# A change to a kernel

A Trainium2 kernel in Tile. Each change is traced through the code before it is run; then its result is given, and at the end why.

## The inputs

From the reference program:

~~~python
D_MODEL = 2048
BATCH = 1
SEQ = 512
DEPTH = 2
D_MIX = D_MODEL
CONV_W = D_MIX // 4
CONV_K = 3
SB_HEADS = 8
SB_HD = 128
SB_W = SB_HEADS * SB_HD
SB_BLOCK = 128
GLA_HEADS = 4
GLA_W = D_MIX - CONV_W - SB_W
GLA_DV = GLA_W // GLA_HEADS
GLA_DK = GLA_DV // 2
GLA_LR = 16
GLA_TAU = 16.0
GLA_CHUNK = 64
EPS = 1e-6
IN_SPLITS = (CONV_W,) * 4 + (SB_W,) * 4 + (GLA_HEADS * GLA_DK,) * 2 + (GLA_W,) * 2 + (GLA_LR,)
N_IN = sum(IN_SPLITS)
kernel_name = "hybrid_conv_stickbreak_gla_parallel"
_drawn_inputs = setup_inputs
def setup_inputs(seed: int = 0) -> dict:
    key = jax.random.key(seed)
    ks = jax.random.split(key, 12)
    f32 = jnp.float32
    n = lambda k, shape: jax.random.normal(k, shape, f32)
    x = n(ks[0], (BATCH, SEQ, D_MODEL))
    norm_g = 1.0 + 0.02 * n(ks[1], (DEPTH, D_MODEL))
    w_in = n(ks[2], (DEPTH, D_MODEL, N_IN)) * D_MODEL ** -0.5
    conv_w = n(ks[3], (DEPTH, CONV_K, CONV_W)) * CONV_K ** -0.5
    conv_b = 0.02 * n(ks[4], (DEPTH, CONV_W))
    sb_qn_g = 1.0 + 0.02 * n(ks[5], (DEPTH, SB_HD))
    sb_kn_g = 1.0 + 0.02 * n(ks[6], (DEPTH, SB_HD))
    gla_w_up = n(ks[7], (DEPTH, GLA_LR, GLA_HEADS * GLA_DK)) * GLA_LR ** -0.5
    gla_b_up = 0.02 * n(ks[8], (DEPTH, GLA_HEADS * GLA_DK))
    gla_on_g = 1.0 + 0.02 * n(ks[9], (DEPTH, GLA_DV))
    w_out = n(ks[10], (DEPTH, D_MIX, D_MODEL)) * (D_MIX ** -0.5) * 0.5
    return {"x": x, "norm_g": norm_g, "w_in": w_in, "conv_w": conv_w, "conv_b": conv_b,
            "sb_qn_g": sb_qn_g, "sb_kn_g": sb_kn_g, "gla_w_up": gla_w_up, "gla_b_up": gla_b_up,
            "gla_on_g": gla_on_g, "w_out": w_out}
def setup_inputs(seed=0):
    import zlib
    import numpy as np
    out = dict(_drawn_inputs(seed))
    spreads = {}
    factors = {'norm_g': 4.135,
     'conv_b': 26.472,
     'sb_qn_g': 35.278,
     'sb_kn_g': 35.661,
     'gla_b_up': 63.602,
     'gla_on_g': 64.0}
    for name, (base, spread) in spreads.items():
        noise = np.random.default_rng([zlib.crc32(name.encode()), seed]).standard_normal(out[name].shape)
        drawn = base * np.exp(spread * noise) if base else spread * noise
        out[name] = __import__('jax').numpy.asarray(drawn.astype(out[name].dtype))
    for name, factor in factors.items():
        out[name] = (out[name] * factor).astype(out[name].dtype)
    return out
~~~

## The kernel

This version passes the check below. Parts that the changes do not touch are left out, as marked.

~~~python
import concourse.bass as bass
import concourse.tile as tile
from concourse import bass_isa, mybir
from concourse._compat import with_exitstack
F32 = mybir.dt.float32
F16 = mybir.dt.float16
BF16 = mybir.dt.bfloat16
I32 = mybir.dt.int32
U8 = mybir.dt.uint8
AF = mybir.ActivationFunctionType
ALU = mybir.AluOpType
AX = mybir.AxisListType
LNEXP = "natural_log_exp_and_others"
PSUM = bass.MemoryType.PSUM
DRAM = bass.MemoryType.DRAM
P = 128
EPS = 1e-6
TAU = 16.0
XBITS = 7.0
RED = bass_isa.ReduceOp
CV_H, CV_B, CV_C, CV_G = 0, 512, 1024, 1536
SB_Q, SB_K, SB_V, SB_G = 2048, 3072, 4096, 5120
GL_Q, GL_K, GL_V, GL_G, GL_LR = 6144, 6400, 6656, 7168, 7680
QUICK = ((3, 4, 6), (3, 4, 5, 6))
QUICK_IN = ("conv c 1", "gla gate 1", "conv g 1") + tuple(f"{n} {j}" for n in "gqk" for j in range(4))
AHEAD = (8, 17, 21)
TWICE = ("wm", "wgm", "wq", "ws", "wp", "vu", "bm", "bsmix", "gsmix", "lr", "xr0", "xrm", "xrt", "xtot", "xrstd", "xrs", "qz")
CHUNKS = ((((3, 0), (2, 512)), (3, 2)), (((1, 0), (0, 256)), (1, 0)))
@with_exitstack
def hybrid_trunk(ctx, tc, x, norm_g, w_in, conv_w, conv_b, sb_qn_g, sb_kn_g,
                 gla_w_up, gla_b_up, gla_on_g, w_out, out):
    nc = tc.nc
    V, S, G, T = nc.vector, nc.scalar, nc.gpsimd, nc.tensor
    depth, D = norm_g.shape
    seq = x.shape[1]
    KT = D // P
    NT = seq // P
    HK = KT // 2
    GW = 256
    LR = 16
    GX = GW + LR
    NG = D // GW
    const = ctx.enter_context(tc.tile_pool(name="const", bufs=1))
    stage = ctx.enter_context(tc.tile_pool(name="stage", bufs=2))
    wpool = ctx.enter_context(tc.tile_pool(name="wpool", bufs=3))
    big = ctx.enter_context(tc.tile_pool(name="big", bufs=2))
    work = ctx.enter_context(tc.tile_pool(name="work", bufs=2))
    small = ctx.enter_context(tc.tile_pool(name="small", bufs=2))
    psp = ctx.enter_context(tc.tile_pool(name="psp", bufs=3, space=PSUM))
    psz = ctx.enter_context(tc.tile_pool(name="psz", bufs=2, space=PSUM))
    psm = ctx.enter_context(tc.tile_pool(name="psm", bufs=1, space=PSUM))
    dram = ctx.enter_context(tc.tile_pool(name="dram", bufs=1, space=DRAM))
    uid = [0]
    def nm(s):
        uid[0] += 1
        return f"{s}_{uid[0]}"
    def sm(n, tag, bufs=None):
        return small.tile([P, n], F32, tag=tag, name=nm(tag), bufs=bufs or 1 + (tag in TWICE))
    def wk(shape, tag, bufs=None, dt=F32):
        return work.tile(shape, dt, tag=tag, name=nm(tag), bufs=bufs)
    def newbig(tag, shape, dt, side):
        return big.tile(shape, dt, tag=f"big{side}", name=nm(tag))
    def bank(pool, tag):
        return pool.tile([P, 512], F32, tag=tag, name=nm("ps" + tag))
    def bank2():
        return psz.tile([P, 2, 512], F32, tag="z", name=nm("psz"))
    S.preload_act_table_set(LNEXP)
    xin = x.rearrange("b s d -> (b s) d")
    xs = dram.tile([seq, D], F32, tag="xs", name="xs")
    xt = [newbig("x", [P, 2, D], F32, 1) for _ in range(2)]
    def xload(t):
        nc.sync.dma_start(xt[t // 2][:, t % 2, :], xin[t * P:(t + 1) * P, :])
    grow = wk([4, D // 4], "e")
    nc.sync.dma_start(grow, norm_g[0].rearrange("(r c) -> r c", r=4))
    ngr = const.tile([P, depth, KT], F32, tag="ngr", name="ngr")
# ... lines 76 to 79 left out
    ones = const.tile([P, 1], F32, tag="ones", name="ones")
    V.memset(ones, 1.0)
    epst = const.tile([P, 1], F32, tag="epst", name="epst")
# ... lines 83 to 91 left out
    ident = const.tile([P, P], F32, tag="ident", name="ident")
    V.tensor_scalar(ident, colno, pno, None, ALU.is_equal)
    LEV = [64, 32, 16, 8, 4, 2, 1, 0]
    masks = const.tile([P, len(LEV), P], U8, tag="masks", name="masks")
    def make_masks():
        bits = wk([P, 2, P], "e", dt=I32)
        V.tensor_copy(bits[:, 0, :], colno)
        V.tensor_copy(bits[:, 1, :], pno.to_broadcast([P, P]))
        V.tensor_tensor(bits[:, 0, :], bits[:, 0, :], bits[:, 1, :], ALU.bitwise_xor)
        far = bits[:, 1, :].bitcast(F32)
        V.tensor_copy(far, bits[:, 0, :])
        V.tensor_scalar(bits[:, 1, :], bits[:, 1, :], 0x7F800000, None, ALU.bitwise_and)
        for li, h in enumerate(LEV):
            V.tensor_scalar(masks[:, li, :], far, float(h), None, ALU.is_equal)
    avg = const.tile([P, 1], F32, tag="avg", name="avg")
    G.memset(avg, 1.0 / P)
    HT = P // 2
    def gains(l):
        gb = [wk([P, D // 2], "g") for _ in range(2)]
        for h in range(2):
            S.dma_start(gb[h], norm_g[l, h * (D // 2):(h + 1) * (D // 2)].partition_broadcast(P))
        return gb
    NP = depth * (12 + 4 + 1 + 1 + 2 + 1)
# ... lines 115 to 129 left out
    par = const.tile([P, NP], F32, tag="par", name="par")
    def pcol(k, i):
        return par[:, base[k] + i:base[k] + i + 1]
    def allmax(src, n, tag):
        gm = sm(n, tag + "gm")
        G.partition_all_reduce(gm, src, P, RED.absmax)
        return gm
    def pow2(dst, m, lift, tag):
        c = sm(dst.shape[-1], tag + "pc")
        V.tensor_scalar(c, m, 2.0 ** -90, None, ALU.max)
        V.tensor_scalar(c.bitcast(I32), c.bitcast(I32), 0x7F800000, None, ALU.bitwise_and)
        V.tensor_scalar(dst, c, 2.0 ** lift, None, ALU.mult)
    tables = []
    def order(a, b):
        tc.add_manual_dep(a.ins, b.ins.name, mybir.DependencyInfo(
            mybir.DependencyClass.NoSync, mybir.DependencyReason.DATA), reason="order")
    def rsqrt(dst, src, scale, n, tag):
        r0 = sm(n, tag + "r0")
        ln = S.activation(r0, src, AF.Ln, scale=scale, bias=epst)
        if tables:
            order(ln, tables[-1])
        S.activation(r0, r0, AF.Exp, scale=-0.5)
        m = sm(n, tag + "rm")
        V.tensor_scalar(m, src, scale, EPS, ALU.mult, ALU.add)
        t = sm(n, tag + "rt")
        V.scalar_tensor_tensor(t, r0, -0.5, r0, ALU.mult, ALU.mult)
        V.tensor_tensor(t, t, m, ALU.mult)
        V.scalar_tensor_tensor(dst, t, 1.5, r0, ALU.add, ALU.mult)
    def rsqrt_bits(m, tag):
        n = m.shape[-1]
        r = sm(n, tag + "r0")
        V.tensor_scalar(r.bitcast(I32), m.bitcast(I32), -0.5, float(0x5F375A86), ALU.mult, ALU.add)
        t = sm(n, tag + "rt")
        for i in range(3):
            V.tensor_tensor(t, r, r, ALU.mult)
            V.scalar_tensor_tensor(t, t, -0.5, m, ALU.mult, ALU.mult)
            V.scalar_tensor_tensor(r, t, 1.5, r, ALU.add, ALU.mult)
        return r
    identb = const.tile([P, P], BF16, tag="identb", name="identb")
# ... lines 169 to 171 left out
    def gain_bits(i):
        S.activation(g3[:, i, :], grow, AF.Copy)
        if i < 2:
            V.tensor_tensor(grow, grow, g3[:, i, :], ALU.subtract)
    gps_ = [bank2(), bank2()]
    def spread(h):
        for a in range(2):
            r = 2 * h + a
            for i in range(3):
                T.matmul(gps_[h][:, a, :], identb[:4, r:r + 1].to_broadcast([4, P]), g3[:, i, :], start=i == 0,
                         stop=i == 2)
    def gain_copy(h):
        gb.append(wk([P, D // 2], "g"))
        S.activation(gb[h], gps_[h].rearrange("p a c -> p (a c)"), AF.Copy)
    xun = const.tile([P, depth], F32, tag="xun", name="xun")
    kg = const.tile([P, depth, P], F32, tag="kg", name="kg")
    zun = const.tile([P, depth], F32, tag="zun", name="zun")
    nzun = const.tile([P, depth], F32, tag="nzun", name="nzun")
    nbu = const.tile([P, depth, 2], F32, tag="nbu", name="nbu")
    onmax = const.tile([P, depth], F32, tag="onmax", name="onmax")
    gmx = sm(depth, "gmx")
    gain_bits(0)
    V.tensor_reduce(gmx, ngr, AX.X, ALU.max, apply_absolute_value=True)
# ... lines 195 to 205 left out
    xsc = const.tile([P, depth], F32, tag="xsc", name="xsc")
# ... lines 207 to 209 left out
    for lift in range(2):
        inoff.append(const.tile([P, depth], F32, tag=f"inoff{lift}", name=f"inoff{lift}"))
# ... lines 212 to 214 left out
    cmask = const.tile([P, P], BF16, tag="cmask", name="cmask")
    V.tensor_scalar(cmask, colno, pno, -1e30, ALU.is_ge, ALU.mult)
    heads = const.tile([P, 2], F16, tag="heads", name="heads")
    for h in range(2):
        V.tensor_scalar(heads[:, h:h + 1], pno, 63.5, None, ALU.is_gt if h else ALU.is_lt)
    def layer_consts():
# ... lines 221 to 223 left out
        for l in range(depth):
            V.tensor_reduce(onmax[:, l:l + 1], pcol("on", l), AX.X, ALU.max, apply_absolute_value=True)
            V.tensor_scalar(onmax[:, l:l + 1], onmax[:, l:l + 1], float(P) ** 0.5, None, ALU.mult)
            gq = sm(2, "kg")
            V.scalar_tensor_tensor(gq[:, 0:1], pcol("qn", l), float(P) ** -0.5, pcol("kn", l), ALU.mult, ALU.mult)
            V.tensor_scalar(gq[:, 1:2], allmax(gq[:, 0:1], 1, "k"), 2.0 ** -20, None, ALU.max)
            pow2(zun[:, l:l + 1], gq[:, 1:2], -20.0, "k")
            V.tensor_scalar(nzun[:, l:l + 1], zun[:, l:l + 1], -1.0, None, ALU.mult)
# ... lines 232 to 240 left out
    def spec(name, l, src, cols):
        if name in (QUICK[l] if src is w_out else QUICK_IN):
            quick.add(len(specs))
        specs.append((l, src, cols))
# ... lines 245 to 249 left out
        def conv(j):
            for n, c0 in (("h", CV_H), ("c", CV_C), ("g", CV_G), ("b", CV_B)):
                spec(f"conv {n} {j}", l, w_in, [(c0 + j * GW, GW)])
# ... lines 253 to 263 left out
    def junk(n):
        return wk([P, HK * GX], "junk", 1, dt=U8)[:, :n]
    def fetch(i):
# ... lines 267 to 269 left out
        whole[i] = stage.tile([P, KT, GW], F32, tag="st", name=nm("st"))
# ... lines 271 to 280 left out
    def wmax(i, h):
        if h == 0:
            peak[i] = sm(2 + (i in narrow), "wm")
        sq = S.activation(junk(HK * GW).rearrange("p (k n) -> p k n", k=HK), staged[i][h], AF.Square,
                          accum_out=peak[i][:, h:h + 1])
        if h and i in narrow:
            S.activation(junk(KT * LR).rearrange("p (k n) -> p k n", k=KT), narrow[i], AF.Square,
                         accum_out=peak[i][:, 2:3])
        return sq
    def wscale(i):
# ... lines 291 to 298 left out
        else:
# ... lines 300 to 302 left out
            for j, (a, b) in enumerate(((ones, pk[:, 0:1]), (ones, pk[:, 1:2]), (pk[:, 2:3], pk[:, 2:3]))):
                T.matmul(ps, a.to_broadcast([P, P]), b, start=j == 0, stop=j == 2)
            V.tensor_scalar(m, ps, 2.0 ** -120, None, ALU.max)
        V.tensor_scalar(m.bitcast(I32), m.bitcast(I32), 0x7F000000, 1, ALU.bitwise_and, ALU.logical_shift_right)
        lift = int(i in quick)
        sc = sm(1, "ws")
        V.tensor_scalar(sc.bitcast(I32), m.bitcast(I32), -1.0, float((204 - lift) << 23), ALU.mult, ALU.add)
        u = sm(1, "wu", bufs=6)
        V.tensor_scalar(u.bitcast(I32), m.bitcast(I32), (outoff[l] if src is w_out else inoff)[lift][:, l:l + 1],
                        None, ALU.add)
        loaded[i] = ([], u)
        scales[i] = sc
        return first
    def wpeak0(part):
        if part == 0:
            peak[0] = sm(3, "wm0")
        if part < 2:
            ks = slice(0, HK) if part == 0 else slice(HK // 2, HK)
            n = (ks.stop - ks.start) * GW
            S.activation(junk(n).rearrange("p (k n) -> p k n", n=GW), staged[0][part][:, ks, :GW], AF.Square,
                         accum_out=peak[0][:, part:part + 1])
        else:
            V.tensor_reduce(peak[0][:, 2:3], staged[0][1][:, :HK // 2, :GW], AX.XY, ALU.max,
                            apply_absolute_value=True)
    def whi0(h, q, eng):
        if q == 0:
            wh = wpool.tile([P, HK, GX], F16, tag="wh", name=nm("wh"))
            wl = wpool.tile([P, HK, GX], F16, tag="wl", name=nm("wl"))
            loaded[0][0].append((wh, wl))
        wh = loaded[0][0][h][0]
        ks = slice(q * (HK // 2), (q + 1) * (HK // 2))
        if eng is S:
            S.activation(wh[:, ks, :GW], staged[0][h][:, ks, :GW], AF.Copy, scale=scales[0])
        else:
            V.tensor_scalar(wh[:, ks, :GW], staged[0][h][:, ks, :GW], scales[0], None, ALU.mult)
    hooks, lastmm = [], [None]
    def whi(i, h):
        wh = wpool.tile([P, HK, GX], F16, tag="wh", name=nm("wh"))
        wl = wpool.tile([P, HK, GX], F16, tag="wl", name=nm("wl"))
        hi = S.activation(wh[:, :, :GW], staged[i][h], AF.Copy, scale=scales[i])
        if i in narrow:
            S.activation(wh[:, :, GW:], narrow[i][:, h * HK:(h + 1) * HK, :], AF.Copy, scale=scales[i])
        loaded[i][0].append((wh, wl))
    def wlo(i, h):
        wh, wl = loaded[i][0][h]
        V.scalar_tensor_tensor(wl[:, :, :GW], staged[i][h], scales[i], wh[:, :, :GW], ALU.mult, ALU.subtract)
        if i in narrow:
            V.scalar_tensor_tensor(wl[:, :, GW:], narrow[i][:, h * HK:(h + 1) * HK, :], scales[i], wh[:, :, GW:],
                                   ALU.mult, ALU.subtract)
    def squares(i, mm):
        with tc.high_priority():
            for h in range(2):
                a = wmax(i, h)
                if not h:
                    order(a, mm)
    def parts_of(i, mm):
        with tc.high_priority():
            order(wscale(i), mm)
            if i in quick:
                wsums(i)
                return
            for h in range(2):
                whi(i, h)
                wlo(i, h)
    def hook(mm):
        if hooks:
            hooks.pop(0)(mm)
    def wsums(i):
# ... lines 371 to 373 left out
        for _ in range(3):
            a = [wpool.tile([P, HK, GX], F16, tag=t, name=nm(t)).rearrange("p k c -> p (k c)") for t in ("wh", "wl")]
# ... lines 376 to 379 left out
        def split(b, n):
            h_, l_ = parts[n]
            hi = S.activation(h_, b, AF.Copy, scale=sc)
            V.scalar_tensor_tensor(l_, b, sc, h_, ALU.mult, ALU.subtract)
            return hi
        if specs[i][1] is w_out:
            split(b11, 0)
            V.tensor_tensor(b11, b11, b12, ALU.add)
# ... lines 388 to 397 left out
        G.dma_start(out=b12, in_=b11, accum_op=ALU.add)
# ... lines 399 to 408 left out
    def weights():
        i = cursor[0]
        cursor[0] += 1
        if i + 2 < len(specs):
            with tc.high_priority():
                fetch(i + 2)
        assert not hooks
        if i and i + 1 < len(specs):
            hooks.extend([lambda mm: squares(i + 1, mm), lambda mm: parts_of(i + 1, mm)])
        return loaded.pop(i)
# ... lines 419 to 426 left out
    def xnorm(l, t):
        tot = ssq[:, t, 0:1]
        if l:
            tot = sm(1, "xtot")
            V.tensor_reduce(tot, ssq[:, t, :3], AX.X, ALU.add)
        rstd = sm(1, "xrstd")
        rsqrt(rstd, tot, 1.0 / D, 1, "x")
        rs_ = sm(1, "xrs")
        V.tensor_tensor(rs_, rstd, xsc[:, l:l + 1], ALU.mult)
        xscale[t] = rs_
    def xgain(t, h):
        xv = xt[t // 2][:, t % 2, h * (D // 2):(h + 1) * (D // 2)]
        V.scalar_tensor_tensor(xv, xv, xscale[t], gb[h], ALU.mult, ALU.mult)
    xps = {}
    def xhigh(t, h, dst):
        xv = xt[t // 2][:, t % 2, :]
        xps[t, h] = ps = bank2().rearrange("p a (k c) -> p (a k) c", c=P)
        for i in range(HK):
            k = h * HK + i
            T.matmul(ps[:, i, :], xv[:, k * P:(k + 1) * P], ident, start=i % 4 == 0, stop=True, is_transpose=True,
                     skip_group_check=True)
        S.activation(dst[0][:, t, h * HK:(h + 1) * HK, :], ps, AF.Copy)
    def xlow(t, h, dst, on_pe):
        ps = xps.pop((t, h))
        xh, xl = (a[:, t, h * HK:(h + 1) * HK, :] for a in dst)
        if not on_pe:
            V.tensor_tensor(xl, ps, xh, ALU.subtract)
            return
        for i in range(0, HK, 4):
            T.matmul(ps[:, i:i + 4, :], negi, xh[:, i:i + 4, :], start=False, stop=True, skip_group_check=True)
        S.activation(xl, ps, AF.Copy)
    def xprep(l, t, dst):
# ... lines 459 to 471 left out
    def halves(tag, side):
        return [newbig(tag, [P, NT, KT, P], F16, side) for _ in range(2)]
    mix = halves("x", 0)
    mixd = [dram.tile([P, 2 * NT, KT, P], F16, tag=f"mixd{l}", name=f"mixd{l}") for l in range(depth)]
    def xsquare(t):
        S.activation(junk(D), xt[t // 2][:, t % 2, :], AF.Square, accum_out=ssq[:, t, 0:1])
# ... lines 478 to 529 left out
    for l in range(depth):
        last = l == depth - 1
        xh, xl = mix
        def project_cols():
            w, u = weights()
            ps = [bank(psp, "p") for _ in range(2)]
            for h in range(2):
                wh, wl = w[h]
                for c, o in enumerate(ps):
                    cs = slice(c * P, (c + 1) * P)
                    for kk in range(HK):
                        k = h * HK + kk
# ... lines 542 to 545 left out
                        mm = T.matmul(o, wl[:, kk, cs], xh[:, :, k, :], start=False, stop=en)
                        if not h and not c and kk in (0, HK - 1):
                            hook(mm)
            lastmm[0] = mm
            return ps, u
        def tok_mm(o, ah, al, w, t, k, n, st_, en):
            wh, wl = w[k // HK]
            kk = k % HK
            T.matmul(o, ah[:, t, k, :], wh[:, kk, :n], start=st_, stop=False, skip_group_check=True)
            T.matmul(o, ah[:, t, k, :], wl[:, kk, :n], start=False, stop=False, skip_group_check=True)
            return T.matmul(o, al[:, t, k, :], wh[:, kk, :n], start=False, stop=en, skip_group_check=True)
        def project_toks(ah, al, late=()):
            w, u = weights()
            ps = [bank(psp, "p") for _ in range(2)]
            rounds = [[k for k in range(h * HK, (h + 1) * HK) if k not in late] for h in range(2)] + [list(late)]
            lastk = [q for q in rounds if q][-1][-1]
            for ks in rounds:
                for t in range(NT):
                    o = ps[t // 2][:, (t % 2) * GW:(t % 2 + 1) * GW]
                    for k in ks:
                        mm = tok_mm(o, ah, al, w, t, k, GW, k == 0 and t % 2 == 0, k == lastk)
                        if not t and k == 0 or t == 1 and k == rounds[0][-1]:
                            hook(mm)
            return ps, u
        def sums_of(src, parts, room):
            def do(f, *a):
                steps.append(f(*a))
            for t in range(2):
                (h11, h12), (h21, h22), (l11, l12), (l21, l22) = (
                    (a[:, q, 0::2, :], a[:, q, 1::2, :]) for a in src for q in (t, t + 2))
                def put(n, a):
                    hi, lo = (p_[:, t] for p_ in parts[n])
                    S.activation(hi, a, AF.Copy)
                    do(V.tensor_tensor, lo, a, hi, ALU.subtract)
                e, g, f = room(t)
                do(V.tensor_tensor, f, h22, l22, ALU.add)
# ... lines 582 to 593 left out
        def msums():
            parts = [[wk([P, 2, HK, P], tag, bufs, F16) for _ in range(2)] for tag, bufs in
                     (("zw", None), ("v", None), ("th", 2))]
            parts.append([wk([P, 2, HK, P], tag, 1, F16) for tag in ("raw", "qp")])
            if last:
                free = [a[:, n] for a in [newbig("x", [P, 4, HK, P], F32, 1) for _ in range(2)] for n in range(3)]
                return sums_of(mix, parts, lambda t: free[3 * t:3 * t + 3])
            return sums_of(mix, parts, lambda t: [wk([P, HK, P], tag) for tag in ("g", "g", "kT")])
        def xsums():
            parts = []
            for _ in range(2):
                a = newbig("s", [P, 4, 2, HK, P], F16, 1 - l)
                parts.extend([a[:, 2 * n], a[:, 2 * n + 1]] for n in range(2))
            return sums_of((xh, xl), parts, lambda t: [wk([P, HK, P], tag) for tag in ("zw", "zw", "g")])
        def project_quick(src, sums, y, cols):
# ... lines 609 to 613 left out
            def prod(o, w, a, start, stop=False):
                for t in range(1 if cols else 2):
                    for kk in range(HK):
                        for i, (p_, q_) in enumerate(((0, 0), (0, 1), (1, 0))):
                            st_ = start and t == kk == i == 0
                            en = stop and kk == HK - 1 and i == 2
                            if cols:
                                mm = T.matmul(o, w[q_][:, kk, :], a[p_][:, :, kk, :], start=st_, stop=en,
                                              skip_group_check=True)
                            else:
                                mm = T.matmul(o[:, t * P:(t + 1) * P], a[p_][:, t, kk, :], w[q_][:, kk, :], start=st_,
                                              stop=en, skip_group_check=True)
                            if start and t == kk == 0 and i == 2 and o is pa:
                                hook(mm)
                return mm
# ... lines 629 to 634 left out
            S.activation(y12, za, AF.Copy)
            V.tensor_tensor(y21, zb, y12, ALU.subtract)
            prod(pf, w22, a12_s, True)
            prod(pd, wT3, a11_21, False)
            S.activation(y22, zd, AF.Copy)
            prod(pa, w21, a12, False)
            prod(pb, wt1, a21_22, False, True)
            S.activation(y11, za, AF.Copy)
            V.tensor_tensor(y12, zb, y12, ALU.subtract)
            V.tensor_tensor(y22, y12, y22, ALU.subtract)
            lastmm[0] = prod(pd, wT4, a22, False, True)
            V.tensor_tensor(y12, zf, y12, ALU.add)
            yield 0, u
            V.tensor_tensor(y21, zd, y21, ALU.subtract)
            yield 2, u
        def project(cols, dst):
            if cursor[0] not in quick:
                return project_cols() if cols else project_toks(xh, xl)
            y = dst()
            for _, u in project_quick((xh, xl), insums, y, cols):
                pass
            if cols:
                return [y[:, c, :] for c in range(2)], u
            return [y[:, 2 * b:2 * b + 2, :].rearrange("p a c -> p (a c)") for b in range(2)], u
        def project_by_token(ah, al, n):
            w, u = weights()
            ps = []
            for t in range(NT):
                o = bank(psp, "p")
                for i, (a_, part) in enumerate(((ah, 0), (al, 0), (ah, 1))):
                    for k in range(KT):
                        mm = T.matmul(o[:, :n], a_[:, t, k, :], w[k // HK][part][:, k % HK, :n],
                                      start=i == 0 and k == 0, stop=i == 2 and k == KT - 1)
                        if not t and (not i and not k or i == 2 and k == KT - 1):
                            hook(mm)
                ps.append(o)
                yield t, o, u
        def project_gate(mx=None, logistic=False):
            g = []
            def dst():
                g.append(wk([P, 2, seq], "g"))
                return g[0]
            ps, u = project(True, dst)
            quick_ = bool(g)
            g = dst() if not quick_ else g[0]
            for c in range(2):
                y = g[:, c, :]
                if logistic:
                    a = wk([P, seq], "ga") if quick_ else y
                    tables.append(S.activation(a, ps[c], AF.Sigmoid, scale=u))
                    for b in tables[-9:-1]:
                        order(tables[-1], b)
                    V.scalar_tensor_tensor(y, ps[c], u, a, ALU.mult, ALU.mult)
                    continue
                S.activation(y, ps[c], AF.Copy, scale=u)
                a = wk([P, seq], "ga")
                S.activation(a, y, AF.Abs)
                S.activation(a, a, AF.Exp, scale=-1.0)
                S.activation(a, a, AF.Ln, bias=1.0)
                V.scalar_tensor_tensor(a, y, 0.0, a, ALU.min, ALU.subtract)
                tables.append(S.activation(a, a, AF.Exp))
                V.tensor_tensor(y, y, a, ALU.mult)
            if mx is not None:
                V.tensor_reduce(mx, g, AX.XY, ALU.max, apply_absolute_value=True)
            return g, u
        steps = []
        pmix = sm(8, "pmix")
        split, common = set(), []
        def mixscale(j, m, tag, top=11.0):
            pow2(pmix[:, j:j + 1], m, -top, tag)
            s_ = sm(1, tag + "smix")
            V.reciprocal(s_, pmix[:, j:j + 1])
            return s_
        mix = []
        def mixsplit(k, y, s_, dead):
            y3 = y.rearrange("p (t c) -> p t c", c=P)
            s_ = common[0] if common else s_
            split.add(k)
            if mix:
                hi, lo = (a[:, :, k, :] for a in mix)
            else:
                hl = dead.bitcast(F16).rearrange("p (i t c) -> p i t c", i=2, t=NT)
                hi, lo = hl[:, 0], hl[:, 1]
            S.activation(hi, y3, AF.Copy, scale=s_)
            V.scalar_tensor_tensor(lo, y3, s_, hi, ALU.mult, ALU.subtract)
            if not mix:
                nc.gpsimd.dma_start(mixd[l][:, :, k, :], hl.rearrange("p i t c -> p (i t) c"))
        def mixload():
            mix.extend(halves("m", 1 - l))
            for ks in (slice(0, 2), slice(4, 10), slice(12, KT)):
                assert all(k in split for k in range(ks.start, ks.stop))
                for i in range(2):
                    order(nc.sync.dma_start(mix[i][:, :, ks, :], mixd[l][:, i * NT:(i + 1) * NT, ks, :]), lastmm[0])
        gv = [wk([P, 2, NT, GW], "v", dt=F16) for _ in range(2)]
        gu = sm(2, "gu")
        def split_v(v, t, o):
            S.activation(v[:, 0, t, :], o, AF.Copy, scale=2.0 ** -14)
            V.scalar_tensor_tensor(v[:, 1, t, :], o, 2.0 ** -14, v[:, 0, t, :], ALU.mult, ALU.subtract)
        for t, o, u in project_by_token(xh, xl, GW):
            split_v(gv[0], t, o[:, :GW])
        if l == 0:
            layer_consts()
        V.tensor_scalar(gu[:, 0:1], u, 2.0 ** 35, None, ALU.mult)
        wup = wk([LR, 2 * P], "ga")
        nc.sync.dma_start(wup, gla_w_up[l])
        w3 = wk([LR, 3, 2 * P], "za", dt=BF16)
        wst = wk([P, 2 * P], "kT", dt=BF16)
        for i in range(3):
            S.activation(w3[:, i, :], wup, AF.Copy)
            if i < 2:
                V.tensor_tensor(wup, wup, w3[:, i, :], ALU.subtract)
        for b in range(0, 8, 3):
            for i in range(min(3, 8 - b)):
                nc.sync.dma_start(wst[(b + i) * LR:(b + i + 1) * LR, :], w3[:, i, :])
        tp = bank(psm, "m")
        lr3 = wk([P, NT, 8, LR], "qT", dt=BF16)
        for t, o, u in project_by_token(xh, xl, GX):
            split_v(gv[1], t, o[:, :GW])
            lr = sm(LR, "lr")
            V.tensor_scalar(lr, o[:, GW:GX], u, None, ALU.mult)
            lr_ = lr.rearrange("p (o c) -> p o c", o=1)
            for b, n in ((0, 3), (3, 3), (6, 2)):
                V.tensor_copy(lr3[:, t, b:b + n, :], lr_.to_broadcast([P, n, LR]))
                if b < 6:
                    V.tensor_tensor(lr, lr, lr3[:, t, b, :], ALU.subtract)
            T.matmul(tp[:, t * P:(t + 1) * P], lr3[:, t].rearrange("p b c -> p (b c)"), identb, start=t == 0,
                     stop=t == NT - 1, skip_group_check=True)
        V.tensor_scalar(gu[:, 1:2], u, 2.0 ** 35, None, ALU.mult)
        lrT = wk([P, seq], "e", dt=BF16)
        V.tensor_copy(lrT, tp)
        Pc = wk([P, 2, seq], "raw", 1)
        for p in range(2):
            gp = bank(psm, "m")
            T.matmul(gp, wst[:, p * P:(p + 1) * P], lrT, start=True, stop=True)
            bcol = par[:, base["bu"] + 2 * l + p:base["bu"] + 2 * l + p + 1]
            a = wk([P, seq], "ga")
            S.activation(a, gp, AF.Abs, bias=bcol)
            S.activation(a, a, AF.Exp, scale=-1.0)
            S.activation(a, a, AF.Ln, bias=1.0)
            r_ = wk([P, seq], "za")
            S.activation(r_, gp, AF.Relu, bias=nbu[:, l, p:p + 1], scale=-1.0)
            V.tensor_tensor(a, a, r_, ALU.add)
            for t in range(NT):
                ts_ = slice(t * P, (t + 1) * P)
                V.tensor_tensor_scan(Pc[:, p, ts_], ones.to_broadcast([P, P]), a[:, ts_], 0.0, ALU.mult, ALU.add)
        nT = sm(2 * NT, "nT").rearrange("p (a t) -> p a t", a=2)
        V.tensor_scalar(nT, Pc.rearrange("p a (t c) -> p a t c", c=P)[:, :, :, P - 1], -1.0 / TAU, None, ALU.mult)
        nT01 = sm(2, "nT01")
        V.tensor_tensor(nT01, nT[:, :, 0], nT[:, :, 1], ALU.add)
        if l == 0:
            make_masks()
        scr = [wk([P, 2, 2, seq], *a, F16) for a in (("qp", 1), ("th", 2), ("th", 2))]
        for a in scr:
            G.memset(a, 0.0)
        src16 = [[scr[0][:, b, i, :] for i in range(2)] for b in range(2)]
        tgt16 = [[scr[1][:, b, i, :].rearrange("p (t h c) -> p t h c", t=NT, h=2) for i in range(2)] for b in range(2)]
        att16 = [scr[2][:, i].rearrange("p a c -> p (a c)").rearrange("p (t h c) -> p t h c", t=NT, h=2)
                 for i in range(2)]
        qk = []
        qku = []
        for tag in ("qT", "kT"):
            o = wk([P, 2, seq], tag)
            ps, u = project(True, lambda: o)
            mx = sm(2, tag + "mx")
            for c in range(2):
                V.tensor_reduce(mx[:, c:c + 1], ps[c], AX.X, ALU.max, apply_absolute_value=True)
            gm = allmax(mx, 2, tag)
            m = sm(1, tag + "m")
            V.tensor_tensor(m, gm[:, 0:1], gm[:, 1:2], ALU.max)
            p2 = sm(1, tag + "p2")
            pow2(p2, m, -14.0, tag)
            s_ = sm(1, tag + "s")
            V.reciprocal(s_, p2)
            for c in range(2):
                S.activation(o[:, c, :], ps[c], AF.Copy, scale=s_)
            qk.append(o)
            un = sm(1, tag + "un")
            V.tensor_tensor(un, p2, u, ALU.mult)
            qku.append(un)
        insums = xsums()
        gq, gk = qk
        att_u = sm(1, "attu")
        V.tensor_scalar(att_u, qku[0], qku[1], 0.125, ALU.mult, ALU.mult)
        V.tensor_scalar(gu, gu, att_u, None, ALU.mult)
        gg, gsc, norms = [], [], []
        for p in range(2):
            gmx = sm(1, "ggm")
            gg.append(project_gate(gmx)[0])
            m = sm(1, "gb")
            V.tensor_tensor(m, gmx, onmax[:, l:l + 1], ALU.mult)
            gsc.append(mixscale(6 + p, m, "g"))
        def split_src(e, dst, b):
            hi, lo = (dst(a) for a in src16[b])
            S.activation(hi, e, AF.Copy)
            V.tensor_tensor(lo, e, hi, ALU.subtract)
        def split_tgt(e, b):
            for hh in range(2):
                hs = slice(hh * HT, (hh + 1) * HT)
                eh = e[hs].rearrange("p (g c) -> p g c", c=HT)
                hi, lo = (a[hs, :, hh, :] for a in tgt16[b])
                S.activation(hi, eh, AF.Copy)
                V.tensor_tensor(lo, eh, hi, ALU.subtract)
        def mm3(o, sb, ss, tb, g0, g1):
            for i, (a, b) in enumerate(((0, 0), (0, 1), (1, 0))):
                T.matmul(o, src16[sb][a][:, ss], tgt16[tb][b][:, g0:g1].rearrange("p g h c -> p (g h c)"),
                         start=i == 0, stop=i == 2)
        tsl = [slice(t * P, (t + 1) * P) for t in range(NT)]
        for p in range(2):
            Pp, q_, k_ = Pc[:, p, :], gq[:, p, :], gk[:, p, :]
            attd = wk([P, NT, 2, P], "zw")
            G.memset(attd, 0.0)
            for li, h in enumerate(LEV[:-1]):
                b = li % 2
                e = wk([P, 2, seq // 2], "e")
                def sides(a):
                    a4 = a.rearrange("p (b s j) -> p b s j", s=2, j=h)
                    return a4[:, :, 0, :], a4[:, :, 1, :]
                (P0, P1), (k0, _), (_, q1) = sides(Pp), sides(k_), sides(q_)
                e0, e1 = (e[:, i, :].rearrange("p (b j) -> p b j", j=h) for i in range(2))
                if h > 1:
                    ref = P0[:, :, h - 1:h].to_broadcast([P, seq // (2 * h), h])
                    V.tensor_tensor(e0, P0, ref, ALU.subtract)
                    V.tensor_tensor(e1, ref, P1, ALU.subtract)
                    S.activation(e, e, AF.Exp, scale=1.0 / TAU)
                    V.scalar_tensor_tensor(e0, e0, 1.0, k0, ALU.min, ALU.mult)
                    split_src(e0, lambda a: sides(a)[0], b)
                else:
                    V.tensor_tensor(e1, P0, P1, ALU.subtract)
                    S.activation(e[:, 1, :], e[:, 1, :], AF.Exp, scale=1.0 / TAU)
                    split_src(k_, lambda a: a, b)
                V.scalar_tensor_tensor(e1, e1, 1.0, q1, ALU.min, ALU.mult)
                split_tgt(e[:, 1, :], b)
                aps = bank2()[:, 0, :]
                for t in range(NT):
                    mm3(aps[:, tsl[t]], b, tsl[t], b, t, t + 1)
                V.copy_predicated(
                    attd.rearrange("p t h (b s j) -> p (t h) b s j", s=2, j=h)[:, :, :, 1, :],
                    masks[:, li, :].rearrange("p (o b s j) -> p o b s j", o=1, s=2, j=h)[:, :, :, 1, :].to_broadcast(
                        [P, 2 * NT, HT // h, h]),
                    aps.rearrange("p (t b j) -> p t b j", t=2 * NT, j=h))
            e = wk([P, seq], "e")
            V.tensor_tensor(e, q_, k_, ALU.mult)
            hi, lo = src16[1]
            S.activation(hi, e, AF.Copy, scale=2.0 ** -14)
            V.scalar_tensor_tensor(lo, e, 2.0 ** -14, hi, ALU.mult, ALU.subtract)
            aps = bank2()[:, 0, :2 * NT]
            for t in range(NT):
                for i, a in enumerate((hi, lo)):
                    T.matmul(aps[:, 2 * t:2 * t + 2], a[:, tsl[t]], heads, start=t == i == 0, stop=i == 1,
                             skip_group_check=True)
            own = sm(2 * NT, "own")
            S.activation(own, aps, AF.Copy, scale=2.0 ** 14)
# ... lines 887 to 889 left out
            for two, bias in ((0, (nT[:, p, 0:1], None, nT[:, p, 2:3], None)),
# ... lines 891 to 893 left out
                for t in range(NT):
# ... lines 895 to 897 left out
                    S.activation(et, Pp[:, tsl[t]], AF.Exp, scale=(-1.0 if tgt else 1.0) / TAU,
                                 bias=bias[t] if bias[t] is not None else 0.0)
                    V.scalar_tensor_tensor(et, et, 1.0, (q_ if tgt else k_)[:, tsl[t]], ALU.min, ALU.mult)
                split_src(e[:, 0, :], lambda a: a[:, :256], two)
# ... lines 902 to 915 left out
            ops2 = bank2()
            for hh in range(2):
                ops_ = ops2[:, hh, :]
                seqmm = [(tsl[t], t, [a[:, t, hh, :] for a in att16]) for t in range(NT)]
                for t, cs, a, g0, g1 in ((0, tsl[1], ax[0], 0, 2), (2, tsl[3], ax[0], 2, 4),
                                         (0, slice(256, 512), ax[1], 0, 4), (1, slice(256, 512), ax[2], 0, 4)):
                    seqmm.append((cs, t, [a[:, i].rearrange("p (g h c) -> p g h c", h=2, c=HT)[:, g0:g1, hh, :]
                                          for i in range(2)]))
                for i, (cs, t, a) in enumerate(seqmm):
                    for n, (vi, ai) in enumerate(((0, 0), (0, 1), (1, 0))):
                        T.matmul(ops_[:, cs], gv[p][:, vi, t, hh * P:(hh + 1) * P], a[ai], start=i == n == 0,
                                 stop=i == len(seqmm) - 1 and n == 2, skip_group_check=True)
            def norm(hh, p=p, ops2=ops2):
                ops_ = ops2[:, hh, :]
                sq = wk([P, seq], "e")
                S.activation(sq, ops_, AF.Square, scale=gu[:, p:p + 1])
                ms = bank(psm, "m")
                T.matmul(ms, avg.to_broadcast([P, P]), sq, start=True, stop=True)
                r_ = wk([P, seq], "e")
                S.activation(r_, ms, AF.Ln, bias=epst)
                tables.append(S.activation(r_, r_, AF.Exp, scale=-0.5))
# ... lines 937 to 939 left out
                V.tensor_tensor(r_, r_, sq, ALU.mult)
                o_ = wk([P, seq], "za")
                V.scalar_tensor_tensor(o_, ops_, gu[:, p:p + 1], r_, ALU.mult, ALU.mult)
                V.scalar_tensor_tensor(o_, o_, pcol("on", l), gg[p][:, hh, :], ALU.mult, ALU.mult)
                mixsplit(12 + 2 * p + hh, o_, gsc[p], gg[p][:, hh, :])
            norms.extend([lambda f=norm: f(0), lambda f=norm: f(1)])
            while not p and norms:
                norms.pop(0)()
        def weight_ratio():
            pmx = allmax(pmix, 8, "r")
            V.tensor_reduce(pmx[:, 0:1], pmx, AX.X, ALU.max)
            mixun[l] = pmx[:, 0:1]
            outoff[l] = [sm(depth, f"outoff{lift}") for lift in range(2)]
# ... lines 953 to 959 left out
            for j in [j for j in range(8) if 2 * j in split]:
                ks = slice(2 * j, 2 * j + 1 + (2 * j + 1 in split))
                S.activation(mix[0][:, :, ks, :], mix[0][:, :, ks, :], AF.Copy, scale=rt_[:, j:j + 1])
                V.tensor_scalar(mix[1][:, :, ks, :], mix[1][:, :, ks, :], rt_[:, j:j + 1], None, ALU.mult)
            common.append(rp)
        def conv_in(j, then=lambda: None):
            hb = wk([P, 2, seq], "qT")
            ps, u = project(True, lambda: hb)
            for c in range(2):
                S.activation(hb[:, c, :], ps[c], AF.Copy, scale=u)
            then()
            uc = wk([P, 2, seq], "raw", 1) if j else wk([P, 2, seq], "zw")
            ps, u = project(True, lambda: uc)
            for c in range(2):
                V.scalar_tensor_tensor(uc[:, c, :], ps[c], u, hb[:, c, :], ALU.mult, ALU.mult)
            if j:
                mixload()
            y = wk([P, 2, seq], "kT")
            for c in range(2):
                ch = 2 * j + c
                def w_(i):
                    return pcol("cw", (l * 3 + i) * 4 + ch)
                V.tensor_scalar(y[:, c, :], uc[:, c, :], w_(2), pcol("cb", l * 4 + ch), ALU.mult, ALU.add)
                for d in (1, 2):
                    V.scalar_tensor_tensor(y[:, c, d:], uc[:, c, :seq - d], w_(2 - d), y[:, c, d:], ALU.mult, ALU.add)
            then()
            return y
        def conv_out(j, y, then=lambda: None):
# ... lines 988 to 990 left out
            def limit(m):
                V.tensor_reduce(m, y, AX.XY, ALU.max, apply_absolute_value=True)
                return m
            then()
# ... lines 995 to 999 left out
            for c in range(2):
                V.scalar_tensor_tensor(y[:, c, :], ps[c], u, y[:, c, :], ALU.mult, ALU.mult)
            if not j:
                s_ = mixscale(j, limit(bound[:, 0:1]), "c")
            for c in range(2):
# ... lines 1005 to 1007 left out
        def go():
            if later:
                later.pop(0)()
        def attend(j, qT, kT, qz, vh, vl, vu, g, s_):
            th = [None, None]
            def scores(hh):
                th[hh] = wk([P, 2, 10, P], "th", 2, F16)
                for n, (qtiles, _) in enumerate(CHUNKS):
                    zw = sum((t + 1) * P for t, _ in qtiles)
                    z = bank2().rearrange("p a c -> p (a c)")
                    for t, o in qtiles:
                        for i, (a_, b_) in enumerate(((0, 0), (0, 1), (1, 0))):
                            T.matmul(z[:, o:o + (t + 1) * P], qT[:, a_, t, hh, :], kT[:, b_, :t + 1, hh, :],
                                     start=i == 0 and o % 512 == 0, stop=i == 2, skip_group_check=True)
                    d0, d1 = sorted(o // P + t for t, o in qtiles)
                    zd = z.rearrange("p (b c) -> p b c", c=P)[:, d0:d1 + 1:d1 - d0, :]
# ... lines 1024 to 1028 left out
                    for m, dst in ((0, a), (8, w)):
                        for t, o in qtiles:
                            ts_ = slice(o, o + (t + 1) * P)
                            S.activation(dst[:, ts_], z[:, ts_], AF.Sigmoid,
                                         scale=qz[:, m + 2 * t + hh:m + 2 * t + hh + 1])
                    for t, o in qtiles:
                        back = a[:, o:o + (t + 1) * P][:, ::-1]
# ... lines 1036 to 1041 left out
                    for i, part in enumerate((wh, wl)):
                        nc.sync.dma_start_transpose(th[hh][:, i, 7 * n:7 * n + zw // P, :], part)
            def values(hh):
                hs = slice(hh * P, (hh + 1) * P)
                op = bank(psm, "m").rearrange("p (t c) -> p t c", c=P)
                y = wk([P, NT, P], "e")
                for n, (qtiles, cols) in enumerate(CHUNKS):
                    at = {t: 7 * n + o // P for t, o in qtiles}
                    top, q0 = max(at), min(at)
                    for kt in range(top + 1):
                        ts_ = [t for t in cols if t >= kt]
                        first = at[ts_[0]] + kt
                        step = at[cols[1]] - at[cols[0]]
                        c0 = 2 * n + cols.index(ts_[0])
                        for i, (a_, b_) in enumerate(((vh, 0), (vh, 1), (vl, 0))):
                            T.matmul(op[:, c0:c0 + len(ts_), :], a_[:, kt, hs],
                                     th[hh][:, b_, first:first + (len(ts_) - 1) * step + 1:step, :],
                                     start=n == i == kt == 0, stop=n == 1 and i == 2 and kt == top,
                                     skip_group_check=True)
                V.scalar_tensor_tensor(y, op[:, ::-1, :], vu[:, 1:2], g[:, hh, :].rearrange("p (t c) -> p t c", c=P),
                                       ALU.mult, ALU.mult)
                mixsplit(4 + 2 * j + hh, y.rearrange("p t c -> p (t c)"), s_, g[:, hh, :])
            later.extend((lambda: scores(0), lambda: scores(1), lambda: values(0), lambda: values(1)))
        for j in range(4):
# ... lines 1066 to 1069 left out
            for b in range(2):
                bs = slice(2 * b, 2 * b + 2)
                v3 = ps[b].rearrange("p (a c) -> p a c", a=2)
                S.activation(vh[:, bs, :], v3, AF.Copy, scale=2.0 ** -14)
# ... lines 1074 to 1085 left out
            for n in range(2):
                raw = []
                def dst():
                    raw.append(wk([P, NT, GW], *(("kT",) if n else ("raw", 1))))
                    return raw[0]
                ps, u = project(False, dst)
                copied = bool(raw)
                if not copied:
                    raw.append(wk([P, NT, GW], "raw", 1))
                raw = raw[0]
                for b in range(2):
                    rb = raw[:, 2 * b:2 * b + 2, :]
                    if not copied:
                        S.activation(rb, ps[b].rearrange("p (a c) -> p a c", a=2), AF.Copy)
                    e = wk([P, 2 * GW], "e")
                    for i in range(4):
                        cs = slice(i * P, (i + 1) * P)
                        S.activation(e[:, cs], rb.rearrange("p a c -> p (a c)")[:, cs], AF.Square,
                                     accum_out=sq[:, 8 * n + 4 * b + i:8 * n + 4 * b + i + 1])
# ... lines 1105 to 1107 left out
                r8 = raw.rearrange("p a (h c) -> p (a h) c", c=P)
                if not n:
                    qu = sm(1, "qu")
                    V.tensor_scalar(qu, u, nzun[:, l:l + 1], 2.0 ** 25, ALU.mult, ALU.mult)
# ... lines 1112 to 1119 left out
                V.tensor_tensor(r8, r8, by.to_broadcast([P, 8, P]), ALU.mult)
                top = 2.0 ** 10 if n else 2.0 ** -14
                parts = wk([P, 2, NT * GW], "qp", 1, F16)
                S.activation(parts[:, 0], raw.rearrange("p t c -> p (t c)"), AF.Copy, scale=top)
                V.scalar_tensor_tensor(parts[:, 1], raw.rearrange("p t c -> p (t c)"), top, parts[:, 0],
                                       ALU.mult, ALU.subtract)
                nT_ = wk([P, 2, NT, 2, P], "kT" if n else "qT", dt=F16)
# ... lines 1127 to 1132 left out
        while later:
            go()
        if not last:
            back = S.preload_act_table_set(LNEXP)
            order(back, tables[-1])
            tables.append(back)
        if not last:
            xt = [newbig("x", [P, 2, D], F32, l) for _ in range(2)]
            ssq = sm(NT * NG, "ssq").rearrange("p (t g) -> p t g", g=NG)
# ... lines 1142 to 1144 left out
        def finish(gi, t, n, ps, u, rt, ot):
            cs = slice(gi * GW, (gi + 1) * GW)
            dst = ot[:, t:t + n, :] if last else xt[t // 2][:, t % 2:t % 2 + n, cs]
            out_.setdefault(gi, []).append(
# ... lines 1149 to 1151 left out
            nc.sync.dma_start(to[t * P:(t + n) * P, cs].rearrange("(t p) c -> p t c", p=P), dst)
            if not last and gi >= 5:
                a = gi if gi > 5 else 0
                for i in range(t, t + n):
                    S.activation(junk((gi + 1 - a) * GW), xt[i // 2][:, i % 2, a * GW:(gi + 1) * GW], AF.Square,
                                 accum_out=ssq[:, i, gi - 5:gi - 4])
        for gi in range(NG):
# ... lines 1159 to 1169 left out
            if gi in QUICK[l]:
                y = wk([P, NT, GW], "g")
                for t, u in project_quick(mix, sums, y, False):
                    finish(gi, t, 2, y[:, t:t + 2, :].rearrange("p a c -> p (a c)"), u, rt, ot)
                if gi == max(QUICK[l]) and not last:
                    gb = gains(l + 1)
            elif gi == NG - 1:
                for t, o, u in project_by_token(mh, ml, GW):
                    finish(gi, t, 1, o[:, :GW], u, rt, ot)
                    if not last:
                        with tc.high_priority():
                            xprep(l + 1, t, mix)
            else:
                ps, u = project_toks(mh, ml, (11, 2, 3) if not gi else ())
                for b in range(2):
                    finish(gi, 2 * b, 2, ps[b], u, rt, ot)
_INS = ["x", "norm_g", "w_in", "conv_w", "conv_b", "sb_qn_g", "sb_kn_g",
        "gla_w_up", "gla_b_up", "gla_on_g", "w_out"]
_OUTS = [((1, 512, 2048), "float32")]
def kernel(**inputs):
# ... lines 1190 to 1196 left out
    for name in _INS:
        a = _np.ascontiguousarray(inputs[name])
        arrays[f"in_{name}_dram"] = a
        args.append(nc.dram_tensor(f"in_{name}_dram", a.shape, _mybir.dt.from_np(a.dtype), kind="ExternalInput").ap())
    for i, (shape, dtype) in enumerate(_OUTS):
        dt = _mybir.dt.from_np(_np.dtype(dtype))
        args.append(nc.dram_tensor(f"out_{i}_dram", shape, dt, kind="ExternalOutput").ap())
# ... lines 1204 to 1209 left out
~~~

## The check

Each version is built for the chip and then run in the instruction-level simulator with its race detector on. The run must end, and the outputs must be finite and agree with the reference within bounds. A version can fail by a data race, a semaphore race, a deadlock, NaN or inf, wrong values, a read of memory that it has not written, or a refusal by the build. The simulator fills memory that was never written with NaN and refuses most reads of bytes that still belong to an earlier tile. Tile gives a tile its slot at its first write; tiles of one tag take their slots in the order in which the code first writes them, while other ready work may be reordered; a deadlock over slots is found when the kernel is built.

## Change 1, to the kernel above

~~~diff
--- before.py
+++ after.py
@@ -784,10 +784,9 @@
         if l == 0:
             make_masks()
         scr = [wk([P, 2, 2, seq], *a, F16) for a in (("qp", 1), ("th", 2), ("th", 2))]
-        for a in scr:
-            G.memset(a, 0.0)
+        G.memset(scr[0], 0.0)
         src16 = [[scr[0][:, b, i, :] for i in range(2)] for b in range(2)]
-        tgt16 = [[scr[1][:, b, i, :].rearrange("p (t h c) -> p t h c", t=NT, h=2) for i in range(2)] for b in range(2)]
+        tgt16 = [[scr[1][:, b, i, :seq // 2] for i in range(2)] for b in range(2)]
         att16 = [scr[2][:, i].rearrange("p a c -> p (a c)").rearrange("p (t h c) -> p t h c", t=NT, h=2)
                  for i in range(2)]
         qk = []
@@ -828,16 +827,17 @@
             S.activation(hi, e, AF.Copy)
             V.tensor_tensor(lo, e, hi, ALU.subtract)
         def split_tgt(e, b):
-            for hh in range(2):
-                hs = slice(hh * HT, (hh + 1) * HT)
-                eh = e[hs].rearrange("p (g c) -> p g c", c=HT)
-                hi, lo = (a[hs, :, hh, :] for a in tgt16[b])
-                S.activation(hi, eh, AF.Copy)
-                V.tensor_tensor(lo, eh, hi, ALU.subtract)
+            hi, lo = tgt16[b]
+            S.activation(hi, e, AF.Copy)
+            V.tensor_tensor(lo, e, hi, ALU.subtract)
         def mm3(o, sb, ss, tb, g0, g1):
+            o = o.rearrange("p (g h c) -> p g h c", h=2, c=HT)
             for i, (a, b) in enumerate(((0, 0), (0, 1), (1, 0))):
-                T.matmul(o, src16[sb][a][:, ss], tgt16[tb][b][:, g0:g1].rearrange("p g h c -> p (g h c)"),
-                         start=i == 0, stop=i == 2)
+                for hh in range(2):
+                    hs = slice(hh * HT, (hh + 1) * HT)
+                    T.matmul(o[:, :, hh, :], src16[sb][a][hs, ss],
+                             tgt16[tb][b][hs, g0 * HT:g1 * HT].rearrange("p (g c) -> p g c", c=HT),
+                             start=i == 0, stop=i == 2, skip_group_check=True)
         tsl = [slice(t * P, (t + 1) * P) for t in range(NT)]
         for p in range(2):
             Pp, q_, k_ = Pc[:, p, :], gq[:, p, :], gk[:, p, :]
~~~

### Trace

1. The diff, hunk by hunk.
 - Hunk 1, `scr`: the zero fill of `scr[1]` (tag "th") and `scr[2]` (tag "th") goes; only `scr[0]` (tag "qp") keeps it.
 - Hunk 1, `tgt16`: each entry was [128, 4, 2, 64], head-blocked; it is now [128, 256] F16, the first half of the same 512 columns.
 - Hunk 2, `split_tgt`: one activation and one subtract over all 128 partitions replace two per 64-partition half.
 - Hunk 2, `mm3`: each of the three products becomes two matmuls over K=64, at partitions 0-63 and 64-127, writing interleaved 64-column runs of one PSUM region. `start` and `stop` still follow `i`; `skip_group_check=True` is new.

2. Removed fill of `scr[1]`. The old form needed zeros because one K=128 matmul contracted both heads: head 0's columns had to be zero on rows 64-127. Now head 0 reads rows 0-63 only and head 1 reads rows 64-127 only. Does any read reach an unwritten column? The printed level loop calls `split_tgt(e[:, 1, :], b)` with 256 columns, and both `hi` and `lo` are [128, 256], so every column of `tgt16[b]` is written. The matmul reads `g0 * HT:g1 * HT`: t=0 reads 0:64, t=1 64:128, t=3 192:256. All of it lies inside the written 256. No zero is needed in this buffer for the printed calls.

3. Removed fill of `scr[2]`. `att16` covers 4·2·128 = 1024 columns per part, read as `a[:, t, hh, :]`. Its writers are in lines 902 to 915, which are left out, as are the calls of `mm3` for the boundary pieces. `attd` has the same [P, NT, 2, P] shape and keeps its own `G.memset(attd, 0.0)`. Whether the unseen write covers all 1024 columns cannot be settled here, and the forecast does not rest on it.

4. `split_tgt` shapes. `e[:, 1, :]` is [128, 256] F32 and `hi` is [128, 256] F16, so they match. The subtract takes two SBUF inputs that both start at partition 0. Legal, with no quadrant difference.

5. Operands of the new matmuls. The stationary operand `src16[sb][a][hs, ss]` is [64, 128]; the moving one is [64, g, 64] at the same `hs`. Start partitions 0 and 64 are allowed row positions. `o` for one tile is `aps[:, tsl[t]]`, 128 columns, viewed as [128, 1, 2, 64]. Head 0 of t=0 goes to columns 0-63 and head 1 to columns 64-127; t=3 uses 384-447 and 448-511. The bank holds 512 fp32, so nothing leaves it. The column order (t, h, c) agrees with the `copy_predicated` view `"p (t b j) -> p t b j", t=2 * NT`, so the addresses are right.

6. Are the two heads' matmuls ordered against each other on the bank? `aps = bank2()[:, 0, :]` is one bank of one PSUM tile, and all eight (t, hh) column runs lie in it. For t=0 the queue holds:
 - i=0, hh=0: rows 0-63, bank columns 0-63, output partitions 0-127;
 - i=0, hh=1: rows 64-127, bank columns 64-127, output partitions 0-127;
 - i=1, hh=0; i=1, hh=1; i=2, hh=0; i=2, hh=1, alternating row groups.
 
 The old code used K=128 throughout, one row position, so consecutive writes were a single stream. The new pairs sit in different row tiles. By the Trainium skill's TensorE page, matmuls in distinct row groups run concurrently in the array, starting about 4 ns apart. The Trainium skill's PSUM page says that different row tiles may not access one PSUM bank at the same time and that software must synchronise them; two such writes of one tiling mode into one bank × quadrant raised a collision, from four fp32 columns per matmul. These write 64 columns on all four quadrants.

7. Does anything order that pair? Both are TensorE instructions on one queue, and Tile puts only queue order between two TensorE writes, which does not cover writes from different row tiles to one bank. `hh` is the innermost loop, with no instruction of another engine between the two and no tile boundary: both outputs are slices of the same `aps`. Finishing in program order does not separate their write streams. A middle trip, t=1, i=1, has the same pair at columns 128-191 and 192-255; the last, t=3, i=2, at 384-447 and 448-511. Every pair is exposed, on any schedule that the build emits.

8. Accumulation flags, as a separate question: does head 0's first product survive? On t=0, i=0, hh=0 has `start=True`, so it clears the bank's bits and writes columns 0-63, setting their bits. Then i=0, hh=1 also has `start=True`. The Trainium skill's PSUM page says that such a matmul clears bits over the whole 2 KiB bank on the quadrants written, whatever columns it writes. Both outputs span 128 partitions, so the bits of columns 0-63 go clear and only those of 64-127 are set. At i=1, hh=0 has `start=False`, finds clear bits and overwrites. The hi·hi product of head 0 is lost; hi·lo + lo·hi remains, a small remainder. Head 1 keeps all three products: after its start no further start comes until t=1. On t=1 the starts clear the bits of t=0's finished columns, leaving their data, and the second start again clears head 0's bits. Thus head 0's in-block attention is finite but wrong for every level and tile, and `skip_group_check=True` leaves no group check to object.

9. Remaining places. `own`, `seqmm` and `norm` use full-height operands and are not changed. The slot order of tag "th" is affected only in that `scr[1]` and `scr[2]` get their first write later, `scr[1]` at the first `split_tgt` and `scr[2]` in left-out lines; the next printed users of "th" come in `attend`, after these. No cycle shows.

10. Weighing. Two faults are certain from the printed code. The bank conflict is met first: the very first hh=0/hh=1 pair of `mm3` puts two row tiles into one bank with nothing between them, during the run. The lost hi·hi product arises one matmul later and shows only as values at the comparison. The expected failure is therefore the unordered access to one PSUM bank, with wrong values as the outcome if same-queue row tiles were treated as ordered.

Verdict before the run: it fails with a data race (chance of passing: 3 in 100).

### Result

The version failed with a data race.

~~~text
PsumBankConflict: PSUM bank conflict (core 0): PE WRITE(psz_236_1727) and the earlier PE WRITE(psz_236_1727) both use PSUM bank 3, partitions 0-31, and nothing orders them: the earlier instruction is PE instruction #1654 and engine PE is only synchronized with PE instructions through #1412. PSUM collision: two Tensor Engine matmuls from different row tiles (stationary operands at SBUF partitions 0 and 64, tiling mode 64x128) write the same PSUM bank quadrant (partitions 0-127 and 0-127) without ordering. The PE array runs different row tiles of one tiling mode concurrently; on trn2 this is NRT error 1004 (PSUM_COLLISION) at 4 or more fp32 columns per matmul and silently wrong sums at 1-2 columns.
Prior Instruction I-1728 :  PE Matmult out=[dt.float32@psz_236_1727_set:[[1024, 128], [1, 64]]] in=[dt.float16@th_133_987_set:[[2048, 64], [1, 64]], dt.float16@qp_132_986_set:[[2048, 64], [1, 128]]] start_tensor_calc=True stop_tensor_calc=False tile_size=(64, 128) tile_position=(0, 0) ldweights=False 
Current Instruction I-1729 :  PE Matmult out=[dt.float32@psz_236_1727_set+64:[[1024, 128], [1, 64]]] in=[dt.float16@th_133_987_set+131072:[[2048, 64], [1, 64]], dt.float16@qp_132_986_set+131072:[[2048, 64], [1, 128]]] start_tensor_calc=True stop_tensor_calc=False tile_size=(64, 128) tile_position=(64, 0) ldweights=False 
~~~

## Trying a fix

Steps 6 and 7 found it: instructions I-1728 and I-1729 are the `hh` pair of `mm3`, SBUF partitions 0 and 64, both writing `psz_236_1727` in bank 3. Each head needs its own bank; staging inside `mm3` covers every caller and also cures step 8's flags.

~~~diff
--- before.py
+++ after.py
@@ -833,10 +833,11 @@
         def mm3(o, sb, ss, tb, g0, g1):
             o = o.rearrange("p (g h c) -> p g h c", h=2, c=HT)
-            for i, (a, b) in enumerate(((0, 0), (0, 1), (1, 0))):
-                for hh in range(2):
-                    hs = slice(hh * HT, (hh + 1) * HT)
-                    T.matmul(o[:, :, hh, :], src16[sb][a][hs, ss],
-                             tgt16[tb][b][hs, g0 * HT:g1 * HT].rearrange("p (g c) -> p g c", c=HT),
-                             start=i == 0, stop=i == 2, skip_group_check=True)
+            for hh in range(2):
+                hs = slice(hh * HT, (hh + 1) * HT)
+                part = bank(psp, "p")[:, :(g1 - g0) * HT]
+                for i, (a, b) in enumerate(((0, 0), (0, 1), (1, 0))):
+                    T.matmul(part, src16[sb][a][hs, ss], tgt16[tb][b][hs, g0 * HT:g1 * HT],
+                             start=i == 0, stop=i == 2)
+                S.activation(o[:, :, hh, :], part.rearrange("p (g c) -> p g c", c=HT), AF.Copy)
         tsl = [slice(t * P, (t + 1) * P) for t in range(NT)]
         for p in range(2):
~~~

Each head accumulates three products in its own `psp` bank, so no bank holds two live row tiles and no start clears the other head's bits. Reuse of a bank waits for the ScalarE copy, which waits for the matmuls. The three `psp` slots are free of projections here, so a deadlock is unlikely. The remaining risk lies in left-out lines: whether they write all of `att16` without the removed fill, and their calls of `mm3` and `split_tgt`. Chance of passing: 80 in 100.

The patched version passed the check.

The passing run bears out one bank per head and clears the doubts over `att16` and the left-out calls for the simulator's run; the patched version was not run on a chip. The patch cures the fault and keeps the single zero fill, the compact `tgt16` and the one-pass `split_tgt`. It gives up direct accumulation into `o`, adding two `psp` tiles and two ScalarE copies per `mm3` call. No run tested the accumulation flags alone. The plan's "Each head needs its own bank" is stricter than the rule: the two heads may also share a bank if something orders their writes and no start clears an open group's bits.

## Why change 1 failed

The rule that decides is in the message and the Trainium skill's PSUM page: different row tiles of one tiling mode may not write one bank × quadrant together, even at disjoint columns, and software must order them. Queue order does not do so. Before the change, full-height products in `mm3` used one row position, and the zeros in `scr[1]` kept the heads apart.

On a chip, the message and the PSUM page give error 1004 at 4 or more fp32 columns per matmul, and these write 64.

The trace in hindsight. Steps 6 and 7 decided it, and they hold: the `hh=0`/`hh=1` pair in one bank, with queue order alone between them.

The second fault, in step 8, follows from the PSUM page, but its values were not run. The patched version lacks it, since each head's three products run one after another in a bank of their own with a single start.

Step 3 left the writers of `scr[2]` unseen. The patched version passed without that fill, so no read in the run needed its zeros. Step 9's slot order rested partly on left-out lines; the build of the patched version found no deadlock.

To carry over. When matmuls of one tiling mode run on different row tiles, as the pieces of one matmul split along its contraction do here at SBUF partitions 0 and 64, check that they do not write the same PSUM bank and quadrant without ordering, even at disjoint columns. Check also that a second `start=True` does not clear the bits of a group still open in that bank and quadrant.
